# A change to a kernel

A Trainium2 kernel in Tile for eight cores. Each change is traced through the code before it is run; then its result is given, and at the end why.

## The inputs

From the reference program:

~~~python
D_MODEL = 1024
BATCH = 1
SEQ = 1024
DEPTH = 1
N_META = 16
Q_BLOCK = 128
ATT_HEADS = 8
ATT_KV_HEADS = 2
HEAD_DIM = 64
ATT_W = ATT_HEADS * HEAD_DIM
KV_W = ATT_KV_HEADS * HEAD_DIM
IDX_HEADS = 8
IDX_DIM = 64
TOPK_MAX = 256
ROPE_THETA = 10000.0
CONV_W = D_MODEL // 2
CONV_K = 3
D_FF = 256 * ((8 * D_MODEL // 3 + 255) // 256)
LN_EPS = 1e-5
DEEPNORM_ALPHA = (2.0 * DEPTH) ** 0.25
DEEPNORM_BETA = (8.0 * DEPTH) ** -0.25
PROJ_WIDTHS = (ATT_W, KV_W, KV_W, IDX_HEADS * IDX_DIM, IDX_DIM, IDX_HEADS,
               CONV_W, CONV_W, CONV_W, D_MODEL, D_MODEL)
PROJ_W = sum(PROJ_WIDTHS)
kernel_name = "hybrid_dsa_shortconv_macaron_deepnorm"
_drawn_inputs = setup_float32
def setup_float32(seed: int = 0) -> dict:
    key = jax.random.key(0)
    ks = jax.random.split(key, 20)
    f32 = jnp.float32
    def nrm(k, shape, fan_in, scale=1.0):
        return jax.random.normal(k, shape, f32) * (scale * fan_in ** -0.5)
    def gain(k):
        return 1.0 + 0.02 * jax.random.normal(k, (DEPTH, D_MODEL), f32)
    def bias(k):
        return 0.02 * jax.random.normal(k, (DEPTH, D_MODEL), f32)
    beta = DEEPNORM_BETA
    return {
        "x": jax.random.normal(ks[0], (BATCH, SEQ, D_MODEL), f32),
        "meta_tokens": jax.random.normal(ks[1], (N_META, D_MODEL), f32),
        "ffn1_w_gate": nrm(ks[2], (DEPTH, D_MODEL, D_FF), D_MODEL),
        "ffn1_w_up": nrm(ks[3], (DEPTH, D_MODEL, D_FF), D_MODEL),
        "ffn1_w_down": nrm(ks[4], (DEPTH, D_FF, D_MODEL), D_FF, beta),
        "ln1_g": gain(ks[5]),
        "ln1_b": bias(ks[6]),
        "w_in": nrm(ks[7], (DEPTH, D_MODEL, PROJ_W), D_MODEL),
        "conv_w": nrm(ks[8], (DEPTH, CONV_K, CONV_W), CONV_K),
        "w_att_out": nrm(ks[9], (DEPTH, ATT_W, D_MODEL), ATT_W, beta),
        "w_conv_out": nrm(ks[10], (DEPTH, CONV_W, D_MODEL), CONV_W, beta),
        "w_o": nrm(ks[11], (DEPTH, D_MODEL, D_MODEL), D_MODEL, beta),
        "ln2_g": gain(ks[12]),
        "ln2_b": bias(ks[13]),
        "ffn2_w_gate": nrm(ks[14], (DEPTH, D_MODEL, D_FF), D_MODEL),
        "ffn2_w_up": nrm(ks[15], (DEPTH, D_MODEL, D_FF), D_MODEL),
        "ffn2_w_down": nrm(ks[16], (DEPTH, D_FF, D_MODEL), D_FF, beta),
        "ln3_g": gain(ks[17]),
        "ln3_b": bias(ks[18]),
    }
def setup_float32(seed=0):
    import zlib
    import numpy as np
    out = dict(_drawn_inputs(seed))
    spreads = {}
    factors = {'meta_tokens': 6.29,
     'w_att_out': 2.788,
     'ln2_g': 2.864,
     'ln2_b': 2.72,
     'ln3_g': 2.875,
     'ln3_b': 2.903}
    for name, (base, spread) in spreads.items():
        noise = np.random.default_rng([zlib.crc32(name.encode()), seed]).standard_normal(out[name].shape)
        drawn = base * np.exp(spread * noise) if base else spread * noise
        out[name] = __import__('jax').numpy.asarray(drawn.astype(out[name].dtype))
    for name, factor in factors.items():
        out[name] = (out[name] * factor).astype(out[name].dtype)
    return out
def setup_inputs():
    return {k: jnp.asarray(v).astype(jnp.bfloat16) for k, v in setup_float32(0).items()}
~~~

## The kernel

This version passes the check below. Parts that the changes do not touch are left out, as marked.

~~~python
import ml_dtypes
import numpy as np
import concourse.bass as bass
import concourse.tile as tile
from concourse import mybir, dve_ops
from concourse.replica_groups import get_cc_xor_peer_info
A = mybir.AluOpType
AF = mybir.ActivationFunctionType
F32 = mybir.dt.float32
BF16 = mybir.dt.bfloat16
I32 = mybir.dt.int32
X = mybir.AxisListType.X
NM = 16
ALPHA = 2.0 ** 0.25
EPS = 1e-5
FFH = 1408
NEG = -1.0e30
TOPK = 256
CW = 64 + 64 + 4
EXT = 20
EOWN = 18
def input_shard_spec():
    return {
        "ffn1_w_gate": (None, None, "hbm"),
        "ffn1_w_up": (None, None, "hbm"),
        "ffn1_w_down": (None, "hbm", None),
    }
# ... lines 28 to 46 left out
def kernel(tc, ins, outs):
    with tc.manual_schedule(engines={mybir.EngineType.PE, mybir.EngineType.Activation, mybir.EngineType.DVE, mybir.EngineType.SP, mybir.EngineType.Pool}):
        _kernel(tc, ins, outs)
def _kernel(tc, ins, outs):
# ... lines 51 to 60 left out
    V, S, P, T = nc.vector, nc.scalar, nc.gpsimd, nc.tensor
    with (
        tc.sbuf_pool(name="wp", bufs=9) as wp,
        tc.sbuf_pool(name="cp", bufs=1) as cp,
        tc.sbuf_pool(name="ap", bufs=1) as ap,
        tc.sbuf_pool(name="ap2", bufs=2) as ap2,
        tc.psum_pool(name="ps", bufs=1) as ps,
    ):
        def big():
            return ps.tile([128, 2, 512], F32, name="b2", tag="b2", bufs=3)
        def small(dt=F32):
            return ps.tile([128, 512 if dt == F32 else 1024], dt, name="b1", tag="b1", bufs=2)
        def warm(n, where=None):
            t = small()[:] if where is None else where()[:, 0, :]
            for _ in range(n):
                T.matmul(t, wz[:, 0:128], wz[:], start=True, stop=True)
        def wslot():
            return wp.tile([128, 4096], BF16, name="w", tag="w")
        wz = cp.tile([128, 512], BF16, name="wz")
        V.memset(wz[:], 0.0)
        warm(7)
        x_own = ap.tile([128, 1024], BF16, name="x_own")
        x_oth = ap.tile([128, 1024], BF16, name="x_oth", tag="scr0")
        x_ext = ap.tile([EXT, 1024], BF16, name="x_ext")
        ident_f = ap.tile([128, 128], F32, name="ident_f")
# ... lines 86 to 95 left out
        def hold(t, trig):
            if trig is not None:
                trig[0](t[0:1, 0:1], trig[1])
        def load_gu(wg, wu, c0, n, trig=None):
            t = wslot()
            hold(t, trig)
            v = t[:, 0:16 * n].rearrange("p (h k f) -> p h k f", h=2, k=8)
            nc.sync.dma_start(out=v[:, 0], in_=wg.rearrange("(k p) f -> p k f", p=128)[:, :, c0:c0 + n])
            nc.sync.dma_start(out=v[:, 1], in_=wu.rearrange("(k p) f -> p k f", p=128)[:, :, c0:c0 + n])
            return v
        def load_rows(w, r0, nr, trig=None):
            t = wslot()
            hold(t, trig)
            v = t[:, 0:nr * 1024].rearrange("p (k f) -> p k f", k=nr)
            nc.sync.dma_start(out=v, in_=w[r0 * 128:(r0 + nr) * 128, :].rearrange("(k p) f -> p k f", p=128))
            return v
        def load_win(c0, n, trig=None):
            t = wslot()
            hold(t, trig)
            v = t[:, 0:8 * n].rearrange("p (k f) -> p k f", k=8)
            nc.sync.dma_start(out=v, in_=w_in[:, :, c0:c0 + n])
            return v
        g1, u1, d1 = ins["ffn1_w_gate"][0], ins["ffn1_w_up"][0], ins["ffn1_w_down"][0]
        f1_gu = [(load_gu(g1, u1, 256 * i, min(256, FFH - 256 * i)), min(256, FFH - 256 * i)) for i in range(6)]
        f1_d = [load_rows(d1, 0, 4), load_rows(d1, 4, 4), load_rows(d1, 8, 3)]
        craw = cp.tile([44, 128], BF16, name="craw")
# ... lines 122 to 124 left out
        percore = cp.tile([128, CW], F32, name="percore")
        nc.sync.dma_start(out=percore[:], in_=percore_d[bass.ds(pid * 128, 128), :])
        metat = cp.tile([16, 128], F32, name="metat")
# ... lines 128 to 131 left out
        w_kv = cp.tile([128, 8, 256], BF16, name="w_kv")
        nc.sync.dma_start(out=w_kv[:], in_=w_in[:, :, 512:768])
        w_ki = cp.tile([128, 8, 72], BF16, name="w_ki")
        nc.sync.dma_start(out=w_ki[:], in_=w_in[:, :, 1280:1352])
        def load_row(name, key):
            t = cp.tile([128, 1024], BF16, name=name, tag=name[0], bufs=2)
            nc.sync.dma_start(out=t[:], in_=ins[key][0:1, :].to_broadcast([128, 1024]))
            return t
        ident = cp.tile([128, 128], BF16, name="ident")
        V.tensor_copy(ident[:], ident_f[:])
        eps4 = cp.tile([128, 1], F32, name="eps4")
        V.memset(eps4[:], 4.0 * EPS)
        dum = cp.tile([128, 1], F32, name="dum")
        S.activation(dum[:], eps4[:], AF.Silu)
        ident4 = cp.tile([128, 4, 128], BF16, name="ident4")
        P.tensor_copy(ident4[:], ident[:].unsqueeze(1).to_broadcast([128, 4, 128]))
        onescol = cp.tile([128, 65], BF16, name="onescol")
        P.memset(onescol[:, 0:64], 0.0)
        P.memset(onescol[:, 64:65], 1.0)
        onesbf = cp.tile([128, 128], BF16, name="onesbf")
        P.memset(onesbf[:], 1.0 / 1024.0)
        pair_rcv = ap.tile([128, 2, 512], BF16, name="pair_rcv")
        pair_rcx = ap.tile([128, 8 * EOWN], BF16, name="pair_rcx")
        kiT = ap.tile([65, 1040], BF16, name="kiT")
        kT = [ap.tile([65, 1040], BF16, name=f"kT{g}") for g in range(2)]
        vall = ap.tile([128, 8, 130], BF16, name="vall")
        P.memset(kT[0][64:65, :], 1.0)
        P.memset(kiT[64:65, :], 0.0)
        qiT = ap.tile([65, 8, 128], BF16, name="qiT")
        P.memset(qiT[64:65, :, :], 0.0)
        P.memset(kT[1][64:65, :], 1.0)
        pair_snd = ap.tile([128, 2, 512], BF16, name="pair_snd", tag="xs")
        pair_snx = ap.tile([128, 8 * EOWN], BF16, name="pair_snx")
        vmsg = ap.tile([128, 2, 65], BF16, name="vmsg")
        P.memset(vmsg[:, :, 64:65], 1.0)
        vmeta = ap.tile([16, 2, 65], BF16, name="vmeta")
        P.memset(vmeta[:, :, 64:65], 1.0)
        ws = ap.tile([128, 32], F32, name="ws")
        for i in range(16):
            P.memset(ws[:, i:i + 1], 2.0 ** -i)
        iota8 = ap.tile([128, 9], F32, name="iota8")
# ... lines 173 to 176 left out
        with tc.collective(replica_groups=groups, shared_outs=shared, sems=7) as cc:
            xT = ap.tile([128, 8, 276], BF16, name="xT", tag="xT")
# ... lines 179 to 189 left out
            hT = ap.tile([128, 11, 276], BF16, name="hT", tag="pt")
            ft = 0
            for (w, n) in f1_gu:
                for j in range(n // 128):
# ... lines 194 to 197 left out
                    sg = ap2.tile([128, 512], BF16, name="sg")
# ... lines 199 to 202 left out
            def wd1(f):
                return f1_d[f // 4][:, f % 4, :]
            def pair_send(dst, src, sem):
                for arm in tc.SwitchCoreId([mybir.EngineType.Pool], n=128):
                    peer = get_cc_xor_peer_info(arm.logical % 128, 1, node_id_4=arm.node_id_4)
                    cc.remote_dma(dst, src, remote_sem=cc.sems[sem], pid=peer.peer_pid, routing_id=peer.peer_routing_id, dma_engine_mask=peer.peer_dma_mask)
                    n = bin(peer.peer_dma_mask).count("1")
                cc.wait_inc(cc.sems[sem], n, acquire=[dst])
# ... lines 211 to 228 left out
            pext = ap.tile([128, 8, EOWN], F32, name="pext")
# ... lines 230 to 232 left out
            ccol = cp.tile([128, 44], F32, name="ccol")
            S.copy(ccol[:], pcc[:, 0:44])
            g1c, b1c, g2c, b2c, cw = (ccol[:, 0:8], ccol[:, 8:16], ccol[:, 16:24], ccol[:, 24:32], ccol[:, 32:44])
            def ln_half(y, st, res, coef, src, h):
                sl = slice(h * 512, (h + 1) * 512)
                V.scalar_tensor_tensor(y[:, sl], res[:, sl], coef, src, op0=A.mult, op1=A.add)
                V.bn_stats(st[:, h, :], y[:, sl])
            def ln_finish(st, tagp):
                mv = ap.tile([128, 2], F32, name=tagp + "mv")
                V.bn_aggr(mv[:], st[:].rearrange("p a b -> p (a b)"))
                sd = ap.tile([128, 1], F32, name=tagp + "sd")
                S.activation(sd[:], mv[:, 1:2], AF.Sqrt, bias=eps4[:])
                rstd = ap.tile([128, 1], F32, name=tagp + "rs")
                V.reciprocal(rstd[:], sd[:])
                return mv[:, 0:1], rstd[:]
            def normalise_T(y, mu, rstd, dst, xn, gc, bc):
                for q4 in range(2):
                    sl = slice(q4 * 512, (q4 + 1) * 512)
                    V.tensor_scalar(xn[:, sl], y[:, sl], mu, rstd, op0=A.subtract, op1=A.mult)
                for q4 in range(2):
# ... lines 253 to 256 left out
                    for j in range(4):
                        d = q4 * 4 + j
                        if q4:
                            V.tensor_scalar(dst(d), tp[:, j * 128:(j + 1) * 128], gc[:, d:d + 1], bc[:, d:d + 1], op0=A.mult, op1=A.add)
                        else:
                            S.activation(dst(d), tp[:, j * 128:(j + 1) * 128], AF.Identity, scale=gc[:, d:d + 1], bias=bc[:, d:d + 1])
            y1 = ap.tile([128, 1024], F32, name="y1", tag="f4b")
            st1 = ap.tile([128, 2, 6], F32, name="st1")
# ... lines 265 to 271 left out
            cpen = ap.tile([128, 1024], BF16, name="cpen", tag="cpen")
# ... lines 273 to 275 left out
            h1T = ap.tile([128, 8, EOWN + 128], BF16, name="h1T")
            ye = ap.tile([128, 8, EOWN], F32, name="ye")
            rcx = pair_rcx[:].rearrange("p (d e) -> p d e", d=8)
            P.tensor_scalar(ye[:], xT[:, :, 2:20], 2.0 * ALPHA, None, op0=A.mult)
            P.tensor_tensor(ye[:], ye[:], pext[:], op=A.add)
            P.tensor_tensor(ye[:], ye[:], rcx, op=A.add)
            yeb = ap.tile([128, 8, 2, EOWN], BF16, name="yeb")
            P.tensor_copy(yeb[:, :, 0, :], ye[:])
# ... lines 284 to 287 left out
            cwd = ap.tile([128, 12, 128], BF16, name="cwd")
            P.tensor_tensor(cwd[:], ident[:].unsqueeze(1).to_broadcast([128, 12, 128]), cw.unsqueeze(2).to_broadcast([128, 12, 128]), op=A.mult)
            stx = ap.tile([128, 2 * EOWN], F32, name="stx")
            S.copy(stx[:], pst[:, 0:2 * EOWN])
            mean_e = stx[:, 0:EOWN]
            var_e = ap.tile([128, EOWN], F32, name="var_e")
            P.tensor_tensor(var_e[:], mean_e, mean_e, op=A.mult)
            P.tensor_tensor(var_e[:], stx[:, EOWN:2 * EOWN], var_e[:], op=A.subtract)
            P.tensor_scalar(var_e[:], var_e[:], 0.0, None, op0=A.max)
            sd_e = ap.tile([128, EOWN], F32, name="sd_e")
            S.activation(sd_e[:], var_e[:], AF.Sqrt, bias=eps4[:])
            rstd_e = ap.tile([128, EOWN], F32, name="rstd_e")
# ... lines 300 to 302 left out
            xn1 = ap.tile([128, 1024], BF16, name="xn1", tag="xn")
            normalise_T(y1, mu, rstd, lambda d: h1T[:, d, EOWN:EOWN + 128], xn1, g1c, b1c)
            V.reciprocal(rstd_e[:], sd_e[:])
            bc3 = [128, 8, EOWN]
            P.tensor_tensor(ye[:], ye[:], mean_e.unsqueeze(1).to_broadcast(bc3), op=A.subtract)
            P.tensor_tensor(ye[:], ye[:], rstd_e[:].unsqueeze(1).to_broadcast(bc3), op=A.mult)
            P.tensor_tensor(ye[:], ye[:], g1c.unsqueeze(2).to_broadcast(bc3), op=A.mult)
            P.tensor_tensor(h1T[:, :, 0:EOWN], ye[:], b1c.unsqueeze(2).to_broadcast(bc3), op=A.add)
            def own(k):
                return h1T[:, k, EOWN:EOWN + 128]
            def gate_mm(pg, w2, q4, js):
                for j in js:
                    for k in range(8):
                        T.matmul(pg[:, j * 128:(j + 1) * 128], w2[q4][:, k, j * 128:(j + 1) * 128], own(k), start=(k == 0), stop=(k == 7))
            def gate_tanh(pg, th, q4):
                S.activation(th[:, q4 * 4:q4 * 4 + 4, :], pg[:].rearrange("p (a b) -> p a b", a=4), AF.Tanh, scale=0.5)
            def gate_half(w2, th, q4):
                pg = small()
                gate_mm(pg, w2, q4, range(4))
                gate_tanh(pg, th, q4)
            pk = big()
            pq = big()
            def proj_k(k):
                T.matmul(pk[:, 0, 0:128], own(k), w_kv[:, k, 0:128], start=(k == 0), stop=False)
                T.matmul(pk[:, 0, 128:200], own(k), w_ki[:, k, :], start=False, stop=(k == 7))
                T.matmul(pk[:, 1, 0:128], own(k), w_kv[:, k, 128:256], start=(k == 0), stop=(k == 7))
            def proj_qi(k):
                T.matmul(pq[:, 0, :], own(k), w_qi[:, k, :], start=(k == 0), stop=(k == 7))
# ... lines 331 to 334 left out
            def rope(E, dst, src, nh, n, C, Sn, nm):
                s3 = src.rearrange("p (h d) -> p h d", h=nh)
                t1 = ap2.tile([128, 4, 64], F32, name=nm + "1", tag="rt1")
                E.tensor_tensor(t1[0:n, 0:nh, :], s3, C.unsqueeze(1).to_broadcast([n, nh, 64]), op=A.mult)
                t2 = ap2.tile([128, 4, 64], F32, name=nm + "2", tag="rt2")
                E.tensor_tensor(t2[0:n, 0:nh, 0:32], s3[:, :, 32:64], Sn[:, 0:32].unsqueeze(1).to_broadcast([n, nh, 32]), op=A.mult)
                E.tensor_tensor(t2[0:n, 0:nh, 32:64], s3[:, :, 0:32], Sn[:, 32:64].unsqueeze(1).to_broadcast([n, nh, 32]), op=A.mult)
                E.tensor_tensor(dst, t1[0:n, 0:nh, :], t2[0:n, 0:nh, :], op=A.add)
            kr = ap.tile([128, 3, 64], BF16, name="kr")
            rope(V, kr[:], pk[:, 0, 0:192], 3, 128, rC, rS, "rt")
            S.copy(vmsg[:, :, 0:64], pk[:, 1, 0:128].rearrange("p (g d) -> p g d", g=2))
            wi = ap.tile([128, 8], BF16, name="wi")
            S.activation(wi[:], pk[:, 0, 192:200], AF.Copy, scale=float(512.0 ** -0.5))
            kmsg = ap.tile([64, 3, 128], BF16, name="kmsg")
            for k in range(4, 8):
                proj_qi(k)
            thv = ap.tile([128, 8, 128], BF16, name="thv", tag="thv")
# ... lines 352 to 358 left out
            def r8(t):
                return t.rearrange("p (r c) -> p r c", r=8)
# ... lines 361 to 368 left out
            diag = ap.tile([128, 8, 128], BF16, name="diag", tag="diag")
            P.tensor_tensor(diag[:], ident[:].unsqueeze(1).to_broadcast([128, 8, 128]), wi[:].unsqueeze(2).to_broadcast([128, 8, 128]), op=A.mult)
            w_u = load_win(1352, 512, (S.copy, kmsg[0:1, 0, 0:1]))
            w_gc = load_win(2376, 512)
# ... lines 373 to 378 left out
            qir = ap.tile([128, 8, 64], BF16, name="qir")
# ... lines 380 to 385 left out
            pms = ap.tile([16, 192], F32, name="pms")
            S.copy(pms[:], pm[0:16, 0:192])
            S.copy(vmeta[:, :, 0:64], pm[0:16, 192:320].rearrange("p (g d) -> p g d", g=2))
            km = ap.tile([16, 3, 64], BF16, name="km")
            rope(P, km[:], pms[:], 3, 16, metat[:, 0:64], metat[:, 64:128], "pt")
            gate_mm(pg, w_gv, 0, (1, 2))
            def qi_T(q4, copy):
                tq = small(BF16)
                for j in range(4):
                    T.transpose(tq[0:64, j * 128:(j + 1) * 128], qir[:, q4 * 4 + j, :], ident[:])
                copy(qiT[0:64, q4 * 4:q4 * 4 + 4, :], tq[0:64, 0:512].rearrange("p (h t) -> p h t", h=4))
            qi_T(0, V.tensor_copy)
            gate_mm(pg, w_gv, 0, (3,))
            qi_T(1, S.copy)
            gate_tanh(pg, thv, 0)
            S.activation(thv[:, 0:4, :], thv[:, 0:4, :], AF.Copy, bias=1.0)
            warm(1, big)
            qT = [ap.tile([65, 4, 128], BF16, name=f"qT{g}") for g in range(2)]
            for g in range(2):
                P.memset(qT[g][64:65, :, :], 0.0)
            top_b = ap.tile([128, 1], F32, name="top_b")
            P.memset(top_b[:], 1.0e25)
            sc = ap.tile([128, 1040], F32, name="sc", tag="f4b")
            mx = ap.tile([128, 8], F32, name="mx")
            psc = {}
            rls = {}
            def score_logits(c, hp):
                pi = big()
                for e in range(2):
                    T.matmul(pi[:, e, :], qiT[:, 2 * hp + e, :], kiT[:, 16 + c * 512:16 + (c + 1) * 512], start=True, stop=True)
                rl = ap2.tile([128, 2, 512], BF16, name="rl", tag="rl", bufs=3)
                if hp % 2:
                    V.tensor_scalar(rl[:], pi[:], 0.0, None, op0=A.max)
                else:
                    S.activation(rl[:], pi[:], AF.Relu)
                rls[c, hp] = rl
            def score_acc(c, hp):
                if hp == 0:
                    psc[c] = small()
                for e in range(2):
                    h = 2 * hp + e
                    T.matmul(psc[c][:], diag[:, h, :], rls[c, hp][:, e, :], start=(h == 0), stop=(h == 7))
            def half_stats(c):
                V.custom_op(dve_ops.TENSOR_TENSOR_REDUCE_ADD_MAX, out=sc[:, 16 + c * 512:16 + (c + 1) * 512], in0=psc[c][:], in1=cpen[:, c * 512:(c + 1) * 512], s0=-3.0e38, s1=1.0, accum_out=mx[:, c:c + 1])
                V.tensor_reduce(mx[:, 4 + c:5 + c], psc[c][:], axis=X, op=A.min)
            seq = [(c, hp) for c in range(2) for hp in range(4)]
            for i in range(3):
                score_logits(*seq[i])
            for i, (c, hp) in enumerate(seq):
                score_acc(c, hp)
                if i == 3:
                    half_stats(0)
                if i + 3 < 8:
                    score_logits(*seq[i + 3])
                if i == 4:
                    tkm = big()[:].bitcast(BF16)[:, 0, :]
                    for j in range(3):
                        T.transpose(tkm[0:64, j * 16:(j + 1) * 16], km[:, j, :], ident[0:16, 0:16])
                    S.copy(kiT[0:64, 0:16], tkm[0:64, 32:48])
                    S.copy(kT[0][0:64, 0:16], tkm[0:64, 0:16])
                    S.copy(kT[1][0:64, 0:16], tkm[0:64, 16:32])
                if i == 5:
                    pimm = big()
                    for h in range(8):
                        T.matmul(pimm[:, 0, h * 16:(h + 1) * 16], qiT[:, h, :], kiT[:, 0:16], start=True, stop=True)
                    rm = ap.tile([128, 128], BF16, name="rm")
                    S.activation(rm[:], pimm[:, 0, 0:128], AF.Relu)
            for h in range(8):
                T.matmul(pimm[:, 1, 0:16], diag[:, h, :], rm[:, h * 16:(h + 1) * 16], start=(h == 0), stop=(h == 7))
            half_stats(1)
            V.tensor_copy(sc[:, 0:16], pimm[:, 1, 0:16])
            V.reduce_max(mx[:, 2:3], sc[:, 0:16], axis=X)
            V.tensor_reduce(mx[:, 6:7], sc[:, 0:16], axis=X, op=A.min)
            hi = ap.tile([128, 1], F32, name="hi")
            lo = ap.tile([128, 1], F32, name="lo")
            V.reduce_max(hi[:], mx[:, 0:3], axis=X)
            V.tensor_reduce(lo[:], mx[:, 4:7], axis=X, op=A.min)
            wd = ap.tile([128, 1], F32, name="wd")
            V.tensor_tensor(wd[:], hi[:], lo[:], op=A.subtract)
            V.tensor_scalar(wd[:], wd[:], 1.0625, 1e-30, op0=A.mult, op1=A.max)
            V.scalar_tensor_tensor(lo[:], wd[:], -1.0 / 32.0, lo[:], op0=A.mult, op1=A.add)
            xs = ap.tile([128, 1040], BF16, name="xs", tag="xs")
            junk = ap.tile([128, 1040], BF16, name="junk")
            cnt = ap.tile([128, 1], F32, name="cnt")
            dd = ap.tile([128, 1], F32, name="dd")
            tt = ap.tile([128, 1], F32, name="tt")
            steps = ap.tile([128, 32], F32, name="steps")
            V.tensor_scalar(xs[:], sc[:], lo[:], None, op0=A.subtract)
            V.tensor_scalar(steps[:, 0:16], ws[:, 0:16], wd[:], None, op0=A.mult)
            V.tensor_copy(tt[:], steps[:, 1:2])
            def bisect(first, last):
                for i in range(first, last + 1):
                    V.tensor_scalar(junk[:], xs[:], tt[:], 0.0, op0=A.is_ge, op1=A.add, accum_out=cnt[:])
                    V.tensor_scalar(dd[:], cnt[:], float(TOPK) - 0.5, -0.5, op0=A.is_ge, op1=A.add)
                    V.scalar_tensor_tensor(tt[:], dd[:], steps[:, i:i + 1], tt[:], op0=A.mult, op1=A.add)
            bisect(1, 8)
            cen = ap.tile([128, 1], F32, name="cen")
            V.tensor_tensor(cen[:], lo[:], tt[:], op=A.add)
            V.tensor_scalar(xs[:], sc[:], cen[:], None, op0=A.subtract)
            V.memset(tt[:], 0.0)
            bisect(8, 11)
            top = ap.tile([128, 9], F32, name="top")
            ub = ap.tile([128, 1], F32, name="ub")
            V.scalar_tensor_tensor(ub[:], steps[:, 12:13], 1.0, tt[:], op0=A.mult, op1=A.add)
            V.tensor_scalar(junk[:], xs[:], ub[:], 0.0, op0=A.is_ge, op1=A.add, accum_out=cnt[:])
            lb = ap.tile([128, 1], F32, name="lb")
            V.scalar_tensor_tensor(lb[:], steps[:, 12:13], -1.0625, tt[:], op0=A.mult, op1=A.add)
            V.tensor_tensor(lb[:], lb[:], cen[:], op=A.add)
            zz = ap.tile([128, 1040], F32, name="zz", tag="f4a")
            V.scalar_tensor_tensor(zz[:], junk[:], NEG, sc[:], op0=A.mult, op1=A.add)
            rk = ap.tile([128, 1], F32, name="rk")
            V.tensor_scalar(rk[:], cnt[:], -1.0, float(TOPK), op0=A.mult, op1=A.add)
            V.tensor_scalar(rk[:], rk[:], 9.0, None, op0=A.min)
            V.max(out=top[:, 0:8], in_=zz[:])
            V.tensor_copy(top[:, 8:9], lb[:])
            pick = ap.tile([128, 9], F32, name="pick")
            thr = ap.tile([128, 1], F32, name="thr")
            V.scalar_tensor_tensor(pick[:], iota8[:], rk[:], top[:], op0=A.is_equal, op1=A.mult, accum_out=thr[:])
            V.tensor_tensor(thr[:], thr[:], lb[:], op=A.max)
            pen = ap.tile([128, 1040], BF16, name="pen", tag="cpen")
            V.tensor_scalar(pen[:], sc[:], thr[:], NEG, op0=A.is_lt, op1=A.mult)
            pq = small()
            for k in range(8):
                T.matmul(pq[:], own(k), w_q[:, k, :], start=(k == 0), stop=(k == 7))
            qs = ap.tile([128, 512], F32, name="qs", tag="scr0")
            S.copy(qs[:], pq[:])
            qr = ap.tile([128, 8, 64], BF16, name="qr")
            uc = ap.tile([128, 4, 132], BF16, name="uc")
            gb = ap.tile([128, 4, 128], BF16, name="gb")
            for c in range(4):
                if c % 2 == 0:
                    rope(P, qr[:, c * 2:c * 2 + 4, :], qs[:, c * 128:(c + 2) * 128], 4, 128, rC, rS, "pt")
                puc = big()
                cs = slice(c * 128, (c + 1) * 128)
                for k in range(8):
                    T.matmul(puc[:, 0, 0:132], w_u[:, k, cs], h1T[:, k, 14:146], start=(k == 0), stop=(k == 7))
                for k in range(8):
                    T.matmul(puc[:, 1, 0:132], w_gc[:, k, cs], h1T[:, k, 14:146], start=(k == 0), stop=(k == 7))
                for k in range(8):
                    T.matmul(puc[:, 0, 256:384], w_gb[:, k, cs], own(k), start=(k == 0), stop=(k == 7))
                uS = ap2.tile([128, 132], F32, name="uS")
                S.copy(uS[:], puc[:, 0, 0:132])
                cS = ap2.tile([128, 132], F32, name="cS")
                S.copy(cS[:], puc[:, 1, 0:132])
                P.tensor_tensor(uc[:, c, :], uS[:], cS[:], op=A.mult)
                S.copy(gb[:, c, :], puc[:, 0, 256:384])
            gate_half(w_gv, thv, 1)
            S.activation(thv[:, 4:8, :], thv[:, 4:8, :], AF.Copy, bias=1.0)
            w_ao = load_rows(ins["w_att_out"][0], 0, 4)
            w_oo = [load_rows(ins["w_o"][0], 0, 4), load_rows(ins["w_o"][0], 4, 4)]
            g2, u2, d2 = ins["ffn2_w_gate"][0], ins["ffn2_w_up"][0], ins["ffn2_w_down"][0]
            lg = wslot()[:].rearrange("p (h c) -> p h c", h=4)
            f2_gu = [load_gu(g2, u2, 256 * i, 256) for i in range(2)]
            halo = ap.tile([128, 4, 2], F32, name="halo")
            P.tensor_scalar(halo[:], uc[:, :, 0:2], selA, None, op0=A.mult)
            halo2 = ap.tile([128, 4, 2], F32, name="halo2")
            P.tensor_scalar(halo2[:], uc[:, :, 2:4], selB, None, op0=A.mult)
            P.tensor_tensor(uc[:, :, 2:4], halo[:], halo2[:], op=A.add)
            cv = ap.tile([128, 4, 128], BF16, name="cv")
            pcv = small()
            for c in range(4):
                for j in range(3):
                    T.matmul(pcv[:, c * 128:(c + 1) * 128], cwd[:, 4 * j + c, :], uc[:, c, 2 + j:130 + j], start=(j == 0), stop=(j == 2))
            cvs = ap2.tile([128, 4, 128], F32, name="cvs", tag="rl", bufs=3)
            S.copy(cvs[:], pcv[:].rearrange("p (a b) -> p a b", a=4))
            P.tensor_tensor(cv[:], cvs[:], gb[:], op=A.mult)
            tha = ap.tile([128, 8, 128], BF16, name="tha", tag="tha")
            tq = small(BF16)
            for h in range(8):
                T.transpose(tq[0:64, h * 128:(h + 1) * 128], qr[:, h, :], ident[:])
            for g in range(2):
                S.copy(qT[g][0:64, :, :], tq[0:64, g * 512:(g + 1) * 512].rearrange("p (h t) -> p h t", h=4))
            gate_half(w_ga, tha, 0)
            pls = {}
            def L(h):
                g, j = h // 4, h % 4
                pl = big()
                for c in range(2):
                    T.matmul(pl[:, c, :], qT[g][:, j, :], kT[g][:, 16 + c * 512:16 + (c + 1) * 512], start=True, stop=True)
                if g:
                    pls[h] = lg[:, j, :]
                elif h == 0:
                    pls[h] = ap.tile([128, 1024], BF16, name="lg0", tag="diag")[:]
                elif h < 3:
                    pls[h] = ap2.tile([128, 1024], BF16, name="lg1", tag="rl", bufs=3)[:]
                else:
                    pls[h] = mk[:, 1, :]
                S.copy(pls[h], pl[:].rearrange("p a b -> p (a b)"))
            L(4)
            L(5)
            yc = ap.tile([128, 8, 128], BF16, name="yc", tag="yc")
            for q4 in range(2):
                py = small()
                for j in range(4):
                    d = q4 * 4 + j
                    for k in range(4):
                        T.matmul(py[:, j * 128:(j + 1) * 128], w_co[:, k, d * 128:(d + 1) * 128], cv[:, k, :], start=(k == 0), stop=(k == 3))
                S.copy(yc[:, q4 * 4:q4 * 4 + 4, :], py[:].rearrange("p (a b) -> p a b", a=4))
            L(6)
            gate_half(w_ga, tha, 1)
            L(7)
            plm = small()
            for h in range(8):
                T.matmul(plm[:, h * 16:(h + 1) * 16], qT[h // 4][:, h % 4, :], kT[h // 4][:, 0:16], start=True, stop=True)
            S.activation(dum[:], eps4[:], AF.Exp)
            P.tensor_tensor(thv[:], thv[:], yc[:], op=A.mult)
            pcs = ap.tile([128, 2, 512], F32, name="pcs", tag="xT")
            def conv_out(h):
                pc = big()[:, 0, :] if h else small()[:]
                for k in range(8):
                    T.matmul(pc, thv[:, k, :], w_oo[k // 4][:, k % 4, h * 512:(h + 1) * 512], start=(k == 0), stop=(k == 7))
                S.copy(pcs[:, h, :], pc)
            g3r, b3r = load_row("g3r", "ln3_g"), load_row("b3r", "ln3_b")
            f2_gu += [load_gu(g2, u2, 256 * i, 256) for i in range(2, 5)]
            lm = ap.tile([128, 8, 16], F32, name="lm")
            mm = ap.tile([128, 2, 8], F32, name="mm")
            PT = ap.tile([128, 9, 1024], BF16, name="PT", tag="pt")
            attn = ap.tile([128, 8, 64], BF16, name="attn")
            mneg = ap.tile([128, 8], F32, name="mneg")
            def rowmax(h):
                V.custom_op(dve_ops.TENSOR_TENSOR_REDUCE_ADD_MAX, out=junk[:, 0:1024], in0=pls[h], in1=pen[:, 16:1040], s0=-3.0e38, s1=1.0, accum_out=mm[:, 1, h:h + 1])
            def diagmax(p):
                hs = slice(2 * p, 2 * p + 2)
                V.tensor_tensor(mneg[:, hs], mm[:, 0, hs], mm[:, 1, hs], op=A.max)
                md = ap.tile([128, 2, 128], BF16, name=f"md{p}")
                for e in range(2):
                    V.tensor_scalar(md[:, e, :], ident[:], mneg[:, 2 * p + e:2 * p + e + 1], -1.0, op0=A.mult, op1=A.mult)
                return md
            def putmax(p):
                g, j = p // 2, 2 * (p % 2)
                pmr = misc
                T.matmul(pmr[0:65, 0:256], onescol[:], mds[p][:].rearrange("p a b -> p (a b)"), start=True, stop=True)
                S.copy(qT[g][64:65, j:j + 2, :], pmr[64:65, 0:256].rearrange("p (a b) -> p a b", a=2))
            def E(p, q):
                g, j = p // 2, 2 * (p % 2)
                qv = qT[g][:, j:j + 2, :].rearrange("p a b -> p (a b)")
                iv = ident4[:, 0:2, :].rearrange("p a b -> p (a b)")
                cols = slice(p * 256, (p + 1) * 256)
                if q == 2:
                    pm_ = misc
                    T.matmul(pm_[0:16, :], kT[g][:, 0:16], qT[g][:].rearrange("p a b -> p (a b)"), start=True, stop=False)
                    T.matmul(pm_[0:16, :], pen[:, 0:16], ident4[:].rearrange("p a b -> p (a b)"), start=False, stop=True)
                    S.activation(PT[0:16, 8, g * 512:(g + 1) * 512], pm_[0:16, :], AF.Exp, scale=0.125)
                    return
                pl = big()
                for e in range(4):
                    c0 = 16 + (4 * q + e) * 128
                    o_ = pl[:, e // 2, (e % 2) * 256:(e % 2) * 256 + 256]
                    T.matmul(o_, kT[g][:, c0:c0 + 128], qv, start=True, stop=(g == 0))
                    if g:
                        T.matmul(o_, pen[:, c0:c0 + 128], iv, start=False, stop=True)
                S.activation(PT[:, 4 * q:4 * q + 4, cols], pl[:].rearrange("p a (b c) -> p (a b) c", b=2), AF.Exp, scale=0.125)
            pas = {}
            def PV(p):
                g = p // 2
                pav = pas[g][:, 0:260].rearrange("p (h d) -> p h d", h=4)
                for h in (2 * p, 2 * p + 1):
                    for t in range(9):
                        m = 128 if t < 8 else 16
                        vv = vall[:, t, g * 65:(g + 1) * 65] if t < 8 else vmeta[:, g, :]
                        T.matmul(pav[:, h % 4, :], PT[0:m, t, h * 128:(h + 1) * 128], vv, start=(t == 0), stop=(t == 8))
            def PVout(g):
                pav = pas[g][:, 0:260].rearrange("p (h d) -> p h d", h=4)
                rc = ap2.tile([128, 4, 1], F32, name="rc")
                V.reciprocal(rc[:], pav[:, :, 64:65])
                V.tensor_tensor(attn[:, g * 4:g * 4 + 4, :], pav[:, :, 0:64], rc[:].to_broadcast([128, 4, 64]), op=A.mult)
            attT = ap.tile([128, 4, 128], BF16, name="attT")
            def att_T(g):
                ta = small(BF16)
                for c in range(2):
                    T.transpose(ta[:, c * 128:(c + 1) * 128], attn[:, 4 * g + 2 * c:4 * g + 2 * c + 2, :], ident[:])
                V.tensor_copy(attT[:, 2 * g:2 * g + 2, :], ta[:, 0:256].rearrange("p (a b) -> p a b", a=2))
            def att_out(g):
                for q4 in range(2):
                    for j in range(4):
                        d = q4 * 4 + j
                        for k in (2 * g, 2 * g + 1):
                            T.matmul(py[:, q4, j * 128:(j + 1) * 128], w_ao[:, k, d * 128:(d + 1) * 128], attT[:, k, :], start=(k == 2 and j == 0), stop=(k == 1 and j == 3))
            mk = ap.tile([128, 2, 1024], BF16, name="mk", tag="f4a")
            L(0), L(1)
            conv_out(0)
            L(2), L(3)
            tm = small(BF16)
            for t in range(8):
                T.transpose(tm[:, t * 128:(t + 1) * 128], pen[:, 16 + t * 128:144 + t * 128], ident[:])
            S.activation(mk[:, 0, :], tm[:], AF.Relu, bias=top_b[:])
            V.tensor_tensor(lm[:], plm[:, 0:128].rearrange("p (h m) -> p h m", h=8), pen[:, 0:16].unsqueeze(1).to_broadcast([128, 8, 16]), op=A.add)
            V.tensor_reduce(mm[:, 0, :], lm[:], axis=X, op=A.max)
            h1 = ap.tile([128, 1024], F32, name="h1", tag="h1")
            P.tensor_tensor(h1[:], xn1[:], g1r[:], op=A.mult)
            P.tensor_tensor(h1[:], h1[:], b1r[:], op=A.add)
            P.tensor_scalar(h1[:], h1[:], 2.0 * ALPHA, None, op0=A.mult)
            mds = {}
            def masked(p):
                for q in range(2):
                    pt = PT[:, 4 * q:4 * q + 4, p * 256:(p + 1) * 256].rearrange("p t (h q) -> p t h q", h=2)
                    mv = mk[:, 0, q * 512:(q + 1) * 512].rearrange("p (t q) -> p t q", t=4).unsqueeze(2).to_broadcast([128, 4, 2, 128])
                    V.tensor_tensor(pt, pt, mv, op=A.min)
            for p in (2, 3, 0, 1):
                rowmax(2 * p)
                rowmax(2 * p + 1)
                mds[p] = diagmax(p)
            misc = small()
            pas[1] = small()
            putmax(2)
            E(2, 0), E(2, 1)
            putmax(3)
            E(3, 0), E(3, 1), E(3, 2)
            PV(2)
            conv_out(1)
            P.tensor_tensor(h1[:], h1[:], pcs[:].rearrange("p a b -> p (a b)"), op=A.add)
            putmax(0)
            E(0, 0), E(0, 1)
            PV(3)
            masked(0)
            PVout(1)
            putmax(1)
            E(1, 0), E(1, 1), E(1, 2)
            S.activation(dum[:], eps4[:], AF.Sqrt)
            masked(1)
            att_T(1)
            py = big()
            att_out(1)
            pas[0] = small()
            PV(0), PV(1)
            PVout(0)
            att_T(0)
            att_out(0)
            f2_gu.append(load_gu(g2, u2, 256 * 5, 256))
            mg = ap.tile([128, 8, 128], BF16, name="mg", tag="yc")
            for (d0, d1) in ((0, 2), (2, 4), (4, 8)):
                q4, e = d0 // 4, d0 % 4
                V.scalar_tensor_tensor(mg[:, d0:d1, :], tha[:, d0:d1, :], 1.0, py[:, q4, e * 128:(e + d1 - d0) * 128].rearrange("p (a b) -> p a b", b=128), op0=A.add, op1=A.mult)
            po = [big(), big()]
            for (h, ks) in ((0, range(4)), (1, range(4)), (0, range(4, 8)), (1, range(4, 8))):
                for k in ks:
                    T.matmul(po[h][:, 0, :], mg[:, k, :], w_oo[k // 4][:, k % 4, h * 512:(h + 1) * 512], start=(k == 0), stop=(k == 7))
            y2 = ap.tile([128, 1024], F32, name="y2", tag="f4b")
            st2 = ap.tile([128, 2, 6], F32, name="st2")
            for h in range(2):
                ln_half(y2, st2, h1, 1.0, po[h][:, 0, :], h)
            mu2, rstd2 = ln_finish(st2, "l2")
            warm(12)
            S.activation(dum[:], eps4[:], AF.Silu)
            xn2 = ap.tile([128, 1024], BF16, name="xn2", tag="xn")
            h2T = ap.tile([128, 8, 128], BF16, name="h2T", tag="tha")
            normalise_T(y2, mu2, rstd2, lambda d: h2T[:, d, :], xn2, g2c, b2c)
            h2 = ap.tile([128, 1024], F32, name="h2", tag="h1")
            P.tensor_tensor(h2[:], xn2[:], g2r[:], op=A.mult)
            P.tensor_tensor(h2[:], h2[:], b2r[:], op=A.add)
        every = ap.tile([128, 8, 1024], BF16, name="every", tag="pt")
        with tc.collective(replica_groups=groups, shared_outs=[every[:]], sems=4) as cc:
            hT2 = ap.tile([128, 22, 128], BF16, name="hT2", tag="hT2")
            f2_d = []
            for i in range(11):
                w = f2_gu[i]
                pgu = big()
                for h in range(2):
                    for j in range(2):
                        for k in range(8):
                            T.matmul(pgu[:, h, j * 128:(j + 1) * 128], w[:, h, k, j * 128:(j + 1) * 128], h2T[:, k, :], start=(k == 0), stop=(k == 7))
                sg = ap2.tile([128, 512], BF16, name="sg")
                S.activation(sg[:, 0:256], pgu[:, 0, 0:256], AF.Silu)
                V.tensor_tensor(hT2[:, 2 * i:2 * i + 2, :], sg[:, 0:256].rearrange("p (a b) -> p a b", a=2), pgu[:, 1, 0:256].rearrange("p (a b) -> p a b", a=2), op=A.mult)
                while len(f2_gu) + len(f2_d) < min(17, 9 + i + 1):
                    if len(f2_gu) < 11:
                        f2_gu.append(load_gu(g2, u2, 256 * len(f2_gu), 256))
                    else:
                        f2_d.append(load_rows(d2, 4 * len(f2_d), min(4, 22 - 4 * len(f2_d))))
            S.activation(dum[:], eps4[:], AF.Sqrt)
            y3 = ap.tile([128, 1024], F32, name="y3", tag="f4b")
            st3 = ap.tile([128, 4, 6], F32, name="st3")
            for (c0, n) in ((0, 512), (512, 256), (768, 256)):
                dst = big()[:, 0, 0:n]
                for f in range(22):
                    T.matmul(dst, hT2[:, f, :], f2_d[f // 4][:, f % 4, c0:c0 + n], start=(f == 0), stop=(f == 21))
                V.scalar_tensor_tensor(y3[:, c0:c0 + n], h2[:, c0:c0 + n], 2.0 * ALPHA, dst, op0=A.mult, op1=A.add)
                for c in range(c0, c0 + n, 256):
                    V.bn_stats(st3[:, c // 256, :], y3[:, c:c + 256])
            mu3, rstd3 = ln_finish(st3, "l3")
            nmr = ap.tile([128, 1], F32, name="nmr")
            V.scalar_tensor_tensor(nmr[:], mu3, -1.0, rstd3, op0=A.mult, op1=A.mult)
            o = ap.tile([128, 1024], BF16, name="o", tag="yc")
            xn3 = ap.tile([128, 3, 256], BF16, name="xn3")
            def send(c):
                sl = slice(c * 256, (c + 1) * 256)
                for arm in tc.SwitchCoreId([mybir.EngineType.Pool], n=128):
                    r = arm.logical % 8
                    if r:
                        peer = get_cc_xor_peer_info(arm.logical % 128, r, node_id_4=arm.node_id_4)
                        cc.remote_dma(every[:, r, sl], o[:, sl], remote_sem=cc.sems[c], pid=peer.peer_pid, routing_id=peer.peer_routing_id, dma_engine_mask=peer.peer_dma_mask)
                    elif c == 0:
                        cc.wait_entry_barrier(synchronizes=[every[:]])
            for c in range(1, 4):
                S.activation(xn3[:, c - 1, :], y3[:, c * 256:(c + 1) * 256], AF.Identity, scale=rstd3, bias=nmr[:])
            for c in range(4):
                sl = slice(c * 256, (c + 1) * 256)
                if c:
                    V.tensor_tensor(xn3[:, c - 1, :], xn3[:, c - 1, :], g3r[:, sl], op=A.mult)
                    V.tensor_tensor(o[:, sl], xn3[:, c - 1, :], b3r[:, sl], op=A.add)
                else:
                    V.scalar_tensor_tensor(y3[:, sl], y3[:, sl], mu3, g3r[:, sl], op0=A.subtract, op1=A.mult)
                    V.scalar_tensor_tensor(o[:, sl], y3[:, sl], rstd3, b3r[:, sl], op0=A.mult, op1=A.add)
                send(c)
            for arm in tc.SwitchCoreId([mybir.EngineType.Pool, mybir.EngineType.SP], n=128):
                if arm.logical % 8 == 0:
                    n = sum(bin(get_cc_xor_peer_info(arm.logical % 128, b, node_id_4=arm.node_id_4).peer_dma_mask).count("1") for b in range(1, 8))
                    for c in range(4):
                        cc.wait_inc(cc.sems[c], n, acquire=[every[:, :, c * 256:(c + 1) * 256]])
                    nc.sync.dma_start(out=out[0][0:128, :], in_=o[:])
                    for c in range(4):
                        sl = slice(c * 256, (c + 1) * 256)
                        nc.sync.dma_start(out=out[0][128:1024, sl].rearrange("(r p) d -> p r d", p=128), in_=every[:, 1:8, sl])
~~~

## The check

Each version is built for the chip and then run in the instruction-level simulator with its race detector on. The run must end, and the outputs must be finite and agree with the reference within bounds. A version can fail by a data race, a semaphore race, a deadlock, NaN or inf, wrong values, a read of memory that it has not written, or a refusal by the build. The simulator fills memory that was never written with NaN and refuses most reads of bytes that still belong to an earlier tile. Tile gives a tile its slot at its first write; tiles of one tag take their slots in the order in which the code first writes them, while other ready work may be reordered; a deadlock over slots is found when the kernel is built.

## Change 1, to the kernel above

~~~diff
--- before.py
+++ after.py
@@ -557,6 +557,7 @@
                 S.copy(qT[g][0:64, :, :], tq[0:64, g * 512:(g + 1) * 512].rearrange("p (h t) -> p h t", h=4))
             gate_half(w_ga, tha, 0)
             pls = {}
+            lgp = [ap.tile([128, 2, 1024], BF16, name=f"lgp{p}", tag=t) for p, t in ((0, "hT2"), (1, "f4a"))]
             def L(h):
                 g, j = h // 4, h % 4
                 pl = big()
@@ -564,12 +565,8 @@
                     T.matmul(pl[:, c, :], qT[g][:, j, :], kT[g][:, 16 + c * 512:16 + (c + 1) * 512], start=True, stop=True)
                 if g:
                     pls[h] = lg[:, j, :]
-                elif h == 0:
-                    pls[h] = ap.tile([128, 1024], BF16, name="lg0", tag="diag")[:]
-                elif h < 3:
-                    pls[h] = ap2.tile([128, 1024], BF16, name="lg1", tag="rl", bufs=3)[:]
                 else:
-                    pls[h] = mk[:, 1, :]
+                    pls[h] = lgp[h // 2][:, h % 2, :]
                 S.copy(pls[h], pl[:].rearrange("p a b -> p (a b)"))
             L(4)
             L(5)
@@ -661,7 +658,7 @@
                         d = q4 * 4 + j
                         for k in (2 * g, 2 * g + 1):
                             T.matmul(py[:, q4, j * 128:(j + 1) * 128], w_ao[:, k, d * 128:(d + 1) * 128], attT[:, k, :], start=(k == 2 and j == 0), stop=(k == 1 and j == 3))
-            mk = ap.tile([128, 2, 1024], BF16, name="mk", tag="f4a")
+            mk = ap.tile([128, 1, 1024], BF16, name="mk", tag="diag")
             L(0), L(1)
             conv_out(0)
             L(2), L(3)
@@ -674,35 +671,53 @@
             h1 = ap.tile([128, 1024], F32, name="h1", tag="h1")
             P.tensor_tensor(h1[:], xn1[:], g1r[:], op=A.mult)
             P.tensor_tensor(h1[:], h1[:], b1r[:], op=A.add)
+            mds = {}
+            def masked(p, q):
+                pt = PT[:, 4 * q:4 * q + 4, p * 256:(p + 1) * 256].rearrange("p t (h q) -> p t h q", h=2)
+                mv = mk[:, 0, q * 512:(q + 1) * 512].rearrange("p (t q) -> p t q", t=4).unsqueeze(2).to_broadcast([128, 4, 2, 128])
+                V.tensor_tensor(pt, pt, mv, op=A.min)
+            penb = pen[:, 16:1040].unsqueeze(1).to_broadcast([128, 2, 1024])
+            for p in (0, 1):
+                P.tensor_tensor(lgp[p][:], lgp[p][:], penb, op=A.add)
+            def fold(p):
+                t = lgp[p]
+                n = 512
+                while n >= 32:
+                    V.tensor_tensor(t[:, :, 0:n], t[:, :, 0:n], t[:, :, n:2 * n], op=A.max)
+                    n //= 2
+                V.tensor_reduce(mm[:, 1, 2 * p:2 * p + 2], t[:, :, 0:32], axis=X, op=A.max)
             P.tensor_scalar(h1[:], h1[:], 2.0 * ALPHA, None, op0=A.mult)
-            mds = {}
-            def masked(p):
-                for q in range(2):
-                    pt = PT[:, 4 * q:4 * q + 4, p * 256:(p + 1) * 256].rearrange("p t (h q) -> p t h q", h=2)
-                    mv = mk[:, 0, q * 512:(q + 1) * 512].rearrange("p (t q) -> p t q", t=4).unsqueeze(2).to_broadcast([128, 4, 2, 128])
-                    V.tensor_tensor(pt, pt, mv, op=A.min)
-            for p in (2, 3, 0, 1):
+            conv_out(1)
+            P.tensor_tensor(h1[:], h1[:], pcs[:].rearrange("p a b -> p (a b)"), op=A.add)
+            for p in (2, 3):
                 rowmax(2 * p)
                 rowmax(2 * p + 1)
+                mds[p] = diagmax(p)
+            for p in (0, 1):
+                fold(p)
                 mds[p] = diagmax(p)
             misc = small()
             pas[1] = small()
             putmax(2)
             E(2, 0), E(2, 1)
             putmax(3)
-            E(3, 0), E(3, 1), E(3, 2)
+            E(3, 0), E(3, 1)
+            putmax(0)
+            E(3, 2)
+            E(0, 0)
+            masked(0, 0)
             PV(2)
-            conv_out(1)
-            P.tensor_tensor(h1[:], h1[:], pcs[:].rearrange("p a b -> p (a b)"), op=A.add)
-            putmax(0)
-            E(0, 0), E(0, 1)
+            E(0, 1)
+            masked(0, 1)
             PV(3)
-            masked(0)
+            putmax(1)
             PVout(1)
-            putmax(1)
-            E(1, 0), E(1, 1), E(1, 2)
+            E(1, 0)
+            masked(1, 0)
+            E(1, 1)
+            masked(1, 1)
+            E(1, 2)
             S.activation(dum[:], eps4[:], AF.Sqrt)
-            masked(1)
             att_T(1)
             py = big()
             att_out(1)
~~~

### Trace

1. The hunks, in order.
- Hunk 1 adds `lgp`, two tiles `[128, 2, 1024]` BF16 from `ap`, with tags "hT2" and "f4a".
- Hunk 2 makes `L(0)`..`L(3)` copy into `lgp[h // 2][:, h % 2, :]`. The tiles "lg0" (tag diag), "lg1" (tag rl) and `mk[:, 1, :]` lose that use.
- Hunk 3 shrinks `mk` to one plane and moves it from tag f4a to tag diag.
- Hunk 4 does several things. Two Pool additions add `pen` to `lgp`, and `fold(p)` replaces `rowmax` for heads 0..3. `conv_out(1)` and the `pcs` addition move ahead of the maxima. `masked` gains the argument `q`. `putmax(0)`, `E(3, 2)`, `E(0, *)`, `putmax(1)` and `PVout(1)` are put in a new order.

2. Space in SBUF.
- Tag hT2 already holds `hT2`, 22*128*2 = 5632 bytes per partition; `lgp0` needs 4096.
- Tag f4a holds `zz`, 1040*4 = 4160 bytes; `lgp1` needs 4096.
- Tag diag holds `diag`, 8*128*2 = 2048 bytes, and `mk` now needs 2048.
- Tag rl keeps `rl` and `cvs`, 2048 bytes each.

Nothing grows.

3. Could the slot of tag f4a close a cycle? `zz` is written by `V.scalar_tensor_tensor(zz[:], ...)` and last read by `V.max(out=top[:, 0:8], in_=zz[:])`. `lgp1` is first written by the ACT copy in `L(2)`. That `V.max` depends only on earlier DVE work and the scores, never on `L(2)` or later ACT work. The slot frees, and `mk` no longer asks for it.

4. Could tag diag do so? `diag` is last read by the PE matmuls into `pimm[:, 1, 0:16]`, before the bisection. `mk` is first written by `S.activation(mk[:, 0, :], tm[:], ...)`, after `pen` exists. No printed line places another tile of this tag between them, since "lg0" is gone.

5. Could tag hT2 do so? `lgp0` is first written by the copy in `L(0)` and last read in `fold(0)`. `hT2` is first written by the DVE multiply of the second collective, behind `fold(0)` on the same queue. Whether an omitted line also uses the tag cannot be seen; among printed lines these two are the only users.

6. Who writes `lgp` before its first read? `L(0), L(1)` fill both planes of `lgp[0]`, and `L(2), L(3)` both planes of `lgp[1]`. Each copy covers 1024 columns, `pl` being 2*512. The Pool additions stand after all four in the code, so every byte has its producer. `L` reads `lgp` from the enclosing function, assigned before the first call `L(4)`.

7. Are the Pool additions legal? `lgp[p][:]` and `penb` are both `[128, 2, 1024]` BF16 in SBUF, and `penb` has step 0 in its middle dimension. The Trainium skill's GPSIMD page forbids PSUM to this engine; no operand is there. The output repeats in0 exactly. Selected columns add 0, so the BF16 logit is unchanged; others become about -1e30, finite in BF16. It is an elementwise addition, without an accumulator output.

8. `fold(p)` by hand.
- First trip: n = 512, columns 0..511 against 512..1023.
- Middle trip: n = 128, columns 0..127 against 128..255.
- Last trip: n = 32, columns 0..31 against 32..63; n becomes 16 and the loop ends.

`tensor_reduce` over `t[:, :, 0:32]` then yields `[128, 2]`, which fits `mm[:, 1, 2 * p:2 * p + 2]`. Does the in-place write damage the input? The output coincides with in0 and is disjoint from in1. The shifted overlap about which the skill's VectorE page warns does not arise, and `tensor_tensor` has no 2-port mode. Maximum is exact, so `mm` agrees with the former fused result. That page also says DRAIN does not protect a same-engine read-after-write; these accesses are through tracked tiles, for which Tile emits the waits.

9. Is every `mm` entry written? `rowmax` writes heads 4..7, `fold(0)` heads 0 and 1, `fold(1)` heads 2 and 3. Each precedes its `diagmax(p)`. `mm[:, 0, :]` comes from the earlier `lm` reduction. `mds` is assigned before any index into it.

10. `conv_out(1)` moved up. It reads `thv`, already multiplied by `yc` before `conv_out(0)`, and both `w_oo` tiles, which `conv_out(0)` also read. Its PSUM tile is a `big()`, following those of `L(2)` and `L(3)`; three slots exist, and its copy to `pcs[:, 1, :]` releases it. The Pool addition of all of `pcs` follows both copies. Pool's order is multiply, add, two `lgp` additions, scale by `2.0 * ALPHA`, add `pcs`: the scale still precedes the addition. No ACT step before that copy needs a later Pool step.

11. Slots of `small`. `plm` holds one until `lm` is written; `conv_out(0)` releases the other, which `tm` takes. `misc` and `pas[1]` take the slots freed by `lm` and the `mk` activation. Both releases stand ahead of `putmax(2)` on their queues, and neither waits on it. `ta` later takes the slot of `misc`, or that of `pas[1]` after `PVout(1)`; the last use of `misc`, `E(1, 2)`, precedes `att_T(1)`.

12. Does the new order break `misc`? Its PE writes run `putmax(2)`, `putmax(3)`, `putmax(0)`, `E(3, 2)`, `putmax(1)`, `E(1, 2)`. ACT reads `misc` after each in the same order, and these are accesses of one tile, whose overwrites wait for its readers. Each group starts with `start=True`, and the groups do not interleave on PE, so the bits cleared per bank and quadrant belong to closed groups.

13. Are the maxima present before use? `E(3, 2)` reads all of `qT[1]`, after `putmax(2)` and `putmax(3)`. `E(0, 0)` reads heads 0 and 1 of `qT[0]`, after `putmax(0)`. `E(1, *)` follows `putmax(1)`, and `E(1, 2)` needs both halves of `qT[0]`, which are filled.

14. `masked(0, 0)` touches PT tiles 0..3, columns 0..255, just written by `E(0, 0)`; `masked(0, 1)` takes tiles 4..7 after `E(0, 1)`. Pair 1 repeats this at columns 256..511. `mv` broadcasts to `[128, 4, 2, 128]`, matching `pt`. All four run before `PV(0), PV(1)`. `PV(2)` and `PV(3)` read columns 512..1023 only.

15. Cross-engine cycle? DVE runs the folds, `masked(0, 0)`, `masked(0, 1)`, `PVout(1)`, `masked(1, 0)`, `masked(1, 1)`. PE runs `E(0, 0)`, `PV(2)`, `E(0, 1)`, `PV(3)`, `putmax(1)`, `E(1, *)`. ACT follows PE. `PVout(1)` needs `PV(3)`, which waits on none of the later DVE work; `putmax(1)` needs `mds[1]`, made before any `masked`. The waits all point backwards. `py` takes its `big()` after every E tile has been read by ACT.

16. Weighing. No fault was found. The riskiest new access is the in-place use of `lgp0` in tag hT2: its producers are closed by `L(0), L(1)` ahead of the Pool additions, and its release by `fold(0)` ahead of the DVE write of `hT2`. The residual doubt is an omitted holder of that tag. The forecast is that the version passes.

Verdict before the run: it passes the check (chance of passing: 88 in 100).

### Result

The version passed the check.

## Why change 1 passed

A near version read memory that it had not written, or went out of bounds:

~~~text
concourse.bass_interp.WorkerFailure: Worker process crashed during simulation: 1 (exit code 1), 2 (exit code 1), 3 (exit code 1), 4 (exit code 1), 5 (exit code 1), 6 (exit code 1), 7 (exit code 1), 8 (exit code 1)
Worker 1 raised RuntimeError: Attempt to read data for sbuf tensor pcs_1839 (id: 166) accessed memory that's potentially conflicting with
- xT_231 (line 178, id: 44)
(The other workers' errors are in this exception's `raised`, and on stderr.)
~~~

From that version to this one:

~~~diff
--- before.py
+++ after.py
@@ -688,6 +688,6 @@
                 V.tensor_reduce(mm[:, 1, 2 * p:2 * p + 2], t[:, :, 0:32], axis=X, op=A.max)
             P.tensor_scalar(h1[:], h1[:], 2.0 * ALPHA, None, op0=A.mult)
+            conv_out(1)
             P.tensor_tensor(h1[:], h1[:], pcs[:].rearrange("p a b -> p (a b)"), op=A.add)
-            conv_out(1)
             for p in (2, 3):
                 rowmax(2 * p)
~~~

The place most easily broken is `pcs`. The tile `[128, 2, 512]` F32 has tag "xT" and lies over `xT`, which is 8*276*2 = 4416 bytes per partition. `conv_out(0)` writes bytes 0..2047 and `conv_out(1)` bytes 2048..4095, while the Pool addition reads `pcs[:]`, all 4096.

Tile's dependencies follow the order of the code, so a read traced before `conv_out(1)` gets no edge from its copy `S.copy(pcs[:, h, :], pc)`. That is the state of the near version, where the `h1` addition stands above `conv_out(1)`. The second half still belongs to `xT`, and the message names exactly this pair, a read of `pcs_1839` in conflict with `xT_231`.

The rule is the checker's, and the message shows it for this read: it refuses most reads of bytes that still belong to an earlier tile. Moving `conv_out(1)` above the addition puts the missing writer first. The kernel before the change had the same order, later on: `conv_out(1)` after `PV(2)`, then the addition.

The scale by `2.0 * ALPHA` still precedes the `pcs` addition, so `h1` is built as before. The new `lgp` reads hold for the same reason, since `L(0)`..`L(3)` fill both planes of both tiles before the Pool additions. On a chip the near order would add leftover bytes; not run.

The trace in hindsight. The forecast was right. Step 10 decided it: "The Pool addition of all of `pcs` follows both copies". It did not mention that `pcs` shares its tag with `xT`, and step 16 ranked `lgp0` as the riskiest access instead.

Step 11 is false in "Both releases stand ahead of `putmax(2)` on their queues": `putmax` issues only on PE and ACT, while the release by `lm` is on DVE, ahead of `diagmax(2)`, whose result `putmax(2)` reads. The conclusion stands. The byte counts of step 2 and the halving of step 8 recount correctly.

Steps 4 and 5 rested on left-out lines for other holders of the tags diag and hT2. The pass shows that no unseen holder broke this version in the simulator.

To carry over. When a change moves a whole-tile read or one of several partial writers of a tile in a reused tag, check that every partial write stands before that read in the code.
